# A change to a kernel

A Trainium2 kernel in raw Bass. Each change is traced through the code before it is run; then its result is given, and at the end why.

## The inputs

From the reference program:

~~~python
D_MODEL = 1024
BATCH = 1
SEQ = 256
DEPTH = 2
GRID_W = 64
CTX_LEN = 256
N_MIXERS = 4
Q_BLOCK = 128
ROPE_BASE = 10000.0
EPS = 1e-6
ADA_CHUNKS = 6
RET_HEADS = 4
RET_DK = D_MODEL // RET_HEADS
RET_DV = 2 * RET_DK
RET_CHUNK = 128
DIFF_HEADS = 8
DIFF_DH = D_MODEL // (2 * DIFF_HEADS)
DIFF_DV = 2 * DIFF_DH
NA_HEADS = 16
NA_DH = D_MODEL // NA_HEADS
NA_WIN_H = 8
NA_WIN_W = 16
MLA_HEADS = 16
MLA_Q_RANK = 256
MLA_KV_RANK = 128
MLA_NOPE = 64
MLA_ROPE = 32
MLA_V = 64
MLA_QK = MLA_NOPE + MLA_ROPE
FFN_HIDDEN = -(-8 * D_MODEL // (3 * 256)) * 256
N_MIXERS_2 = 2
D_FF = 4 * D_MODEL
CONV_WIDTH = 31
CONV_DIM = D_MODEL
MLSTM_INNER = 2 * D_MODEL
MLSTM_HEADS = 4
MLSTM_HEAD_DIM = MLSTM_INNER // MLSTM_HEADS
QKV_CONV_WIDTH = 5
CHUNK = 128
N_A = (DEPTH + 1) // 2
N_B = DEPTH // 2
ALPHA = (2 * DEPTH) ** 0.25
BETA = (8 * DEPTH) ** -0.25
LN_EPS = 1e-5
_drawn_inputs = setup_inputs
def setup_inputs(seed=0):
    out = dict(first_inputs(seed))
    for name, value in second_inputs(seed + 1).items():
        if name != "x":
            out[name + "_2"] = value
    return out
def setup_inputs(seed=0):
    import zlib
    import numpy as np
    out = dict(_drawn_inputs(seed))
    spreads = {}
    factors = {'ret_norm_g': 8.0,
     'diff_q_norm_g': 8.0,
     'diff_k_norm_g': 8.0,
     'diff_lambda': 8.0,
     'diff_subln_g': 24.052,
     'ada_b_2': 2.995,
     'conv_b_pw1_2': 8.0,
     'conv_b_dw_2': 8.0,
     'conv_ln_g_2': 35.719,
     'conv_ln_b_2': 41.824,
     'conv_b_pw2_2': 22.635,
     'ml_b_conv_2': 8.0,
     'ml_b_o_2': 26.115,
     'ml_gn_g_2': 28.546,
     'ml_skip_2': 28.586}
    for name, (base, spread) in spreads.items():
        noise = np.random.default_rng([zlib.crc32(name.encode()), seed]).standard_normal(out[name].shape)
        drawn = base * np.exp(spread * noise) if base else spread * noise
        out[name] = __import__('jax').numpy.asarray(drawn.astype(out[name].dtype))
    for name, factor in factors.items():
        out[name] = (out[name] * factor).astype(out[name].dtype)
    return out
~~~

## The kernel

This version passes the check below. Parts that the changes do not touch are left out, as marked.

~~~python
import math
from contextlib import ExitStack
import numpy as np
import concourse.bass as bass
from concourse import mybir
P = 128
D = 1024
LAT = 256
CTX = 256
TOK = LAT + CTX
DC = D // P
GRID_W = 64
# ... lines 13 to 17 left out
CONV_W, CONV_ROWS = 31, LAT // GRID_W
PE_TAPS = [14] + [10] * 6 + [15]
# ... lines 20 to 35 left out
ADA_TILES = 48
PHASES = [("ret_qk", 16), ("ret_v", 16), ("ret_g", 16), ("ret_out", 16), ("ffn0_in", 44), ("ffn0_out", 22),
# ... lines 38 to 51 left out
BANK_PHASES = [("ret_v", 4, 4), ("ret_out", 1, 8), ("ffn0_out", 1, 8), ("diff_out", 1, 8),
# ... lines 53 to 66 left out
SLOTS = 4
LOOKAHEAD = SLOTS - 1
ADA_FIRST = 16
CTX2_AT = 8
ADA_TENSOR = (3, 5, 7, 9, 11, 13, 15)
def _ada_at(n_tiles, n_ada, end):
    cuts = [n_ada * min(t, end) // end for t in range(n_tiles + 1)]
    return [range(a, b) for a, b in zip(cuts, cuts[1:])]
ADA_AT = {"ret_out": _ada_at(16, 16, 13), "ffn0_out": _ada_at(22, 22, 19)}
VEC_LAYOUT = [("ret_norm_g", 16), ("subln_g", 1), ("ada_b", 4 * ADA_TILES),
              ("decay", 8), ("b_pw1", 16), ("w_dw", 8 * CONV_W), ("b_dw", 8), ("conv_ln_g", 8),
              ("conv_ln_b", 8), ("b_pw2", 8), ("ln1_g", 16), ("ln1_b", 16), ("ln2_g", 16), ("ln2_b", 16),
# ... lines 79 to 146 left out
def program(nc, weights, ada, c_rows_d, x_t, ctx2_t, vecs_d, consts_d, ret_rope_d, ret_decay_d, diff_tab_d, lam_d,
# ... lines 148 to 153 left out
    MUL, ADD, SUB, MAX, MIN = ALU.mult, ALU.add, ALU.subtract, ALU.max, ALU.min
    ctx = ExitStack()
    with ctx:
# ... lines 157 to 165 left out
        H_AT, ARENA, TMP_AT, CONST_AT = 64 * K, 96 * K, 192 * K, 202 * K
# ... lines 167 to 171 left out
        MOD = at("mod", [P, 4 * 2 * ADA_TILES], CONST_AT + 1024)
        VECS = at("vecs", [P, N_VEC], CONST_AT + 1024 + 1536)
        FUSE_AT = CONST_AT + 1024 + 1536 + 4 * ((N_VEC + 7) // 8 * 8)
        FUSE = at("fuse", [P, 6 * DC], FUSE_AT)
# ... lines 176 to 183 left out
        AREA_B, AREA_E, AREA_F = (ada_area("b", H_AT), ada_area("e", ARENA + 44 * K), ada_area("f", ARENA + 64 * K))
        AREA_G = (at("ada_junk_g", [P, 1024], 48 * K), at("ada_ring_g", [P, 2, 1024], 52 * K),
                  at("ada_rows_g", [P, 2, 1024], ARENA + 88 * K))
        ADA_RAW = at("ada_first", [P, ADA_FIRST, 1024], ARENA)
# ... lines 188 to 247 left out
        def conv_rows(T, p, first, n=GRID_W):
            return T[:, p % CONV_RING, :].rearrange("p (r w) -> p r w", w=CONV_PITCH)[:, :, first:first + n]
# ... lines 250 to 315 left out
        PS = [ctx.enter_context(nc.psum_tensor(f"bank{i}", [P, 512], F32)) for i in range(8)]
        sems = {}
        def S(name):
            held = SHARED[name][0] if name in SHARED else name
            if held not in sems:
                sems[held] = ctx.enter_context(nc.semaphore(held))
            return sems[held]
# ... lines 323 to 326 left out
        def vec(name, c=0, n=1):
            return VECS[:, VEC[name] + c:VEC[name] + c + n]
        def mod(layer, chunk, c, stream):
            a = layer * 2 * ADA_TILES + (chunk * DC + c) * 2 + stream
            return MOD[:, a:a + 1]
# ... lines 332 to 350 left out
        def tiles(eng, total, body, f):
            n = total // body
            if n > 1:
                with eng.Fori(0, n) as i:
                    for s in range(body):
                        f(i * body + s, i, s)
            else:
                for s in range(n * body):
                    f(s, 0, s)
            for s in range(total - n * body):
                f(n * body + s, n, s)
        def bank_ready(eng, ph, o, group=0):
# ... lines 363 to 380 left out
        block = ctx.enter_context(nc.Block())
        @block.sync
        def _(sp):
            sp.dma_start(C_ROW, c_rows_d[0:1, 0:2, :]).then_inc(S("c_rows_in"), 16)
            sp.dma_start(ONE_ROW, consts_d[1][0:1, :]).then_inc(S("c_rows_in"), 16)
            for n in range(ADA_FIRST):
# ... lines 387 to 392 left out
            def load_ada(g, slot, area):
                sp.dma_start(area[1][:, slot, :], ada[g + ADA_FIRST]).then_inc(ada_full[slot], 16)
            def load_rows(layer, area):
                first = 0 if layer < 2 else 2
                sp.dma_start(area[2][:, :, :], c_spill[:, first:first + 2, :]).then_inc(S("c_rows_back"), 16)
            def first_ada(g, area):
                sp.wait_ge(S("ada_used"), g)
                for slot in range(2):
                    load_ada(g + slot, slot, area)
            def rows_and_ada(g, layer, area):
                sp.wait_ge(S("ada_used"), g)
                load_rows(layer, area)
                first_ada(g, area)
            def load_early_ada(ph, n_ada, g0, area, ahead=None):
                n0 = FIRST[ph] + SLOTS + LOOKAHEAD
                for t in range(COUNT[ph]):
# ... lines 409 to 413 left out
                    for a in ADA_AT[ph][t]:
                        if a < n_ada - 2:
                            sp.wait_ge(S("ada_used"), g0 + a + 1)
                            load_ada(g0 + a + 2, a % 2, area)
            def load_phase(ph, n_ada=0, g0=0, area=None, goes_on=False, at_tile=0):
                n0 = FIRST[ph] + SLOTS + LOOKAHEAD + at_tile
                total = COUNT[ph] - at_tile - (SLOTS + LOOKAHEAD if ph == PHASES[-1][0] else 0)
                if ph == "ffn0_in" and not at_tile:
                    total = n_ada
                paired = n_ada if goes_on or not n_ada else n_ada - 4
                def step(t, s, with_ada):
# ... lines 425 to 427 left out
                    if with_ada:
                        sp.wait_ge(S("ada_used"), t + (g0 + 1))
                        load_ada(t + (g0 + 2), s % 2, area)
                tiles(sp, paired, 4, lambda t, i, s: step(t, s, True))
                for t in range(paired, n_ada):
                    step(t, t, t < n_ada - 2)
                tiles(sp, total - n_ada, 4, lambda t, i, s: step(t + n_ada, s + n_ada, False))
# ... lines 435 to 446 left out
            rows_and_ada(32, 1, AREA_B)
            def next_rows():
                sp.wait_ge(S("ret_y_lo_done"), 16)
                load_rows(1, AREA_G)
            load_early_ada("ret_out", 16, 32, AREA_B, next_rows)
# ... lines 452 to 454 left out
            sp.wait_ge(S("ada_used"), 48)
            for slot in range(2):
                sp.wait_ge(S("raw_done"), DC + 4 + 2 * slot)
                load_ada(48 + slot, slot, AREA_G)
            load_phase("ffn0_in", 32, 48, AREA_G)
            rows_and_ada(80, 3, AREA_G)
            load_phase("ffn0_in", 12, 80, AREA_G, at_tile=32)
            sp.wait_ge(S("tile_done"), FIRST["ffn0_out"])
            rows_and_ada(92, 3, AREA_B)
            sp.dma_start(X[:, :, :], x_spill).then_inc(S("x_back"), 16)
            load_early_ada("ffn0_out", 22, 92, AREA_B)
# ... lines 466 to 474 left out
            rows_and_ada(120, 3, AREA_F)
            load_phase("mlp0a_in", 16, 120, AREA_F, goes_on=True)
            load_phase("mlp0a_out", 16, 136, AREA_F, goes_on=True)
            load_phase("mlp0b_in", 16, 152, AREA_F, goes_on=True)
            load_phase("mlp0b_out", 8, 168, AREA_F)
# ... lines 480 to 487 left out
        def _(pool):
# ... lines 489 to 501 left out
            pool.wait_ge(S("tile_done"), FIRST["ffn0_out"] + COUNT["ffn0_out"])
# ... lines 503 to 585 left out
        def _(pe):
# ... lines 587 to 704 left out
            def gemm_rows(ph, T, m, free, body=8, granted=0, upd0=None, half=None, ahead=LOOKAHEAD,
# ... lines 706 to 709 left out
                def tile(t, i, s):
                    slot, bank = (g0 + s) % SLOTS, s % 8
                    pe.wait_ge(S("w_lo_done"), t + (g0 + 1))
                    pe.wait_ge(S(free[s % kinds]), i * (body // kinds) + (granted + s // kinds + 1))
# ... lines 714 to 732 left out
                for s in range(ahead, body):
# ... lines 734 to 736 left out
                n = COUNT[ph] // body
                if n > 2:
                    with pe.Fori(1, n) as i:
                        for s in range(body):
                            tile(i * body + s, i, s)
                for t in range(n * body if n > 2 else body, COUNT[ph]):
                    tile(t, t // body, t % body)
# ... lines 744 to 790 left out
            for n in ADA_TENSOR:
# ... lines 792 to 799 left out
                for k in range(DC):
                    last = mm(PS[7][:, 2 * n:2 * n + 2], ADA_RAW[:, n, k * P:(k + 1) * P], vec("c_cols", 2 * k, 2),
# ... lines 802 to 840 left out
            def ret_values(h, t):
# ... lines 842 to 846 left out
                for n, (a, v) in enumerate(keys):
# ... lines 848 to 886 left out
            half_cols("ffn0_out", FHI, FLO, "f_lo_done", 0, None, 1, 1, lambda i: rms_steps(i, 2, 1))
# ... lines 888 to 1040 left out
            def conv_taps(p):
# ... lines 1042 to 1048 left out
                for j in range(PE_TAPS[p]):
                    first = CONV_W - PE_TAPS[p] + j
                    last = split_mm(out, (CDHI[:, p % 2, j, :], CDLO[:, p % 2, j, :]),
                                    (conv_rows(CHI, p, first), conv_rows(CLO, p, first)),
# ... lines 1053 to 1135 left out
            def mlp(j, T, q, m, xbase):
# ... lines 1137 to 1140 left out
                for n, (ph_in, ph_out, done) in enumerate(MLP_PARTS[j]):
# ... lines 1142 to 1210 left out
            def gate_products(n, pair, bank, rows, first, last):
                for f in pair:
                    for half, cols in STREAMS:
                        at = 64 * half + 32 * (f % 2)
                        ins = mm(PS[bank][at:at + 16, L_COLS], w_gate(n, f), rows(f)[:, cols], start=first, stop=last)
# ... lines 1216 to 1284 left out
            def gate_rows(k):
# ... lines 1286 to 1288 left out
                if k in (8, 9):
# ... lines 1290 to 1293 left out
                    for g in range(2):
                        mm(PS[6 + g][0:36, cols], vec("gate_sel", 36 * g, 36)[part, :], GT[part, :],
# ... lines 1296 to 1359 left out
            for h in range(ML_HEADS):
# ... lines 1361 to 1365 left out
                dens = [(n, d, t, i, j, i == len(keys) - 1) for n, (d, t, keys) in enumerate(parts)
                        for i, j in enumerate(keys)]
# ... lines 1368 to 1374 left out
                for n, (d, t, keys) in enumerate(parts):
# ... lines 1376 to 1378 left out
                    for i, j in enumerate(keys):
# ... lines 1380 to 1401 left out
            for n, bank in enumerate((0, 2, 1, 3)):
# ... lines 1403 to 1436 left out
        def _(act):
# ... lines 1438 to 1440 left out
            def hi(n, slot, first=False):
                act.wait_ge(raw_full[slot], raw_full_value(n, slot))
                if not first:
                    act.wait_ge(S("tile_done"), n - LOOKAHEAD)
                f(WHI[:, slot, :], RAW[:, slot, :], ACT.Copy).then_inc(S("w_hi_done"), 1)
            def hi_ahead(ph, t, s):
                n0 = FIRST[ph] + LOOKAHEAD
                hi(t + n0, (n0 + s) % SLOTS, first=isinstance(t, int) and t + n0 < SLOTS)
# ... lines 1449 to 1458 left out
            def std(q, T, bank, ln=0):
                act.wait_ge(S("sq_used"), DC * (q + 1))
                f(tmp(2, T), PS[bank][:, 0:T], ACT.Sqrt, scale=1.0 / D, bias=vec("eps", ln)).then_inc(S("std_done"), 1)
# ... lines 1462 to 1485 left out
            def lat_root(bank, j, ln):
                act.wait_ge(S("lat_used"), N("lat_used", DC * (j + 1)))
                f(tmp(2)[:, L_COLS], PS[bank][:, L_COLS], ACT.Sqrt, scale=1.0 / D, bias=vec("eps", ln))\
                    .then_inc(S("lat_std"), 1)
            def ctx_root(q, ln):
                act.wait_ge(S("sq_used"), sq_at(q) + DC)
                f(tmp(2)[:, C_COLS], PS[3][:, C_COLS], ACT.Sqrt, scale=1.0 / D, bias=vec("eps", ln))\
# ... lines 1493 to 1539 left out
            def shifts(layer, first):
                return lambda c, st: mod(layer, first, c, st)
# ... lines 1542 to 1559 left out
            f(vec("c_cols", 0, 2 * DC), vec("c_cols", 0, 2 * DC), ACT.Silu).then_inc(S("silu_c_done"), 1)
# ... lines 1561 to 1564 left out
            for n in range(LOOKAHEAD):
                hi(n, n, first=True)
# ... lines 1567 to 1594 left out
            def ret_exps(h):
                if h:
                    act.wait_ge(S("decay_used"), h)
                for n, col in enumerate((h, 4 + h, h, 4 + h)):
# ... lines 1599 to 1649 left out
            def ffn(layer, T, q, m, x0):
# ... lines 1651 to 1681 left out
                if layer == 0:
                    weights_only("ffn0_out")
# ... lines 1684 to 1699 left out
            def d_roots(g, part):
                act.wait_ge(S("dtok_sum"), 4 * g + 2 * part + 2)
                cols = d_root(g, 2 * part, 2)
                f(cols, cols, ACT.Sqrt, scale=1.0 / DIFF_DH, bias=vec("eps", 0)).then_inc(S("dtok_std"), 1)
# ... lines 1704 to 1789 left out
            f(WDHI[:, :], vec("w_dw", 0, 8 * CONV_W), ACT.Copy).then_inc(S("conv_w_hi_done"), 1)
            ffn(1, LAT, 3, 3, 16)
            h_hi(4, LAT, shifts(2, 0))
            def conv_diag(p):
                if p >= 2:
                    act.wait_ge(S("conv_pe_done"), p - 1)
                for j in range(PE_TAPS[p]):
                    tap = p * CONV_W + CONV_W - PE_TAPS[p] + j
                    f(CDHI[:, p % 2, j, :], IDENT[:, :], ACT.Copy, scale=vec("w_dw", tap))
# ... lines 1799 to 1801 left out
            for t in range(16):
# ... lines 1803 to 1806 left out
                if t % 2 == 0:
# ... lines 1808 to 1810 left out
                    f(tmp(3 + p % 2), PS[3 * (p % 2)][:, :], ACT.Sigmoid, bias=vec("b_pw1", 8 + p))\
                        .then_inc(S("pw1_gate_free"), 1)
                else:
# ... lines 1814 to 1819 left out
                    for j in range(ACT_TAPS):
                        acc = CACC[:, 2 * (p % 2) + j, :].rearrange("p (r w) -> p r w", w=GRID_W)
                        f(acc, conv_rows(CIN, p, j), ACT.Identity, scale=vec("w_dw", p * CONV_W + j),
                          bias=vec("b_dw", p) if j == 0 else 0.0).then_inc(S("conv_first"), 1)
                    if p + 1 < DC:
                        conv_diag(p + 1)
            def cz_squares(first, last):
                for i in range(first, last):
# ... lines 1828 to 1831 left out
            def cz_root(st):
                cols = STREAMS[st][1]
                act.wait_ge(S("sq_used"), sq_at(4) + DC * (st + 1))
                f(tmp(2)[:, cols], PS[CZ_BANKS[st]][:, L_COLS], ACT.Sqrt, scale=1.0 / D, bias=vec("eps", 1))\
# ... lines 1836 to 1843 left out
            for s, (c, cols) in enumerate(CZ_STEPS):
# ... lines 1845 to 1848 left out
                own(f(z, CZ[:, c, cols], ACT.Silu, scale=vec("conv_ln_g", c), bias=vec("conv_ln_b", c)))
# ... lines 1850 to 1852 left out
            def mlp(j, T, q, m, ln):
# ... lines 1854 to 1856 left out
                for n, (ph, ph_out, done) in enumerate(MLP_PARTS[j]):
# ... lines 1858 to 1886 left out
                for t in range(2):
                    act.wait_ge(S("tok_var"), N("tok_var", t + 1))
                    f(ZCOL[:, t, 2:3], ZCOL[:, t, 1:2], ACT.Sqrt, bias=vec("eps", 1)).then_inc(S("tok_std"), 1)
# ... lines 1890 to 1903 left out
            def x_conv(k):
# ... lines 1905 to 1909 left out
                f(XC[:, k, 0:LAT], M_ACC[:, 0:LAT], ACT.Silu, bias=vec("ml_b_conv", k))
                f(XC[:, k, LAT:TOK], M_ACC[:, ML_CTX:ML_CTX + CTX], ACT.Silu, bias=vec("ml_b_conv", k))\
# ... lines 1912 to 2047 left out
            def down_root(t):
                act.wait_ge(S("down_var"), N("down_var", t + 1))
                f(ZCOL[:, t, 2:3], ZCOL[:, t, 1:2], ACT.Sqrt, bias=vec("eps", 1)).then_inc(S("down_std"), 1)
# ... lines 2051 to 2057 left out
                return PS[4 + 2 * t + c // 4][:, c % 4 * P:(c % 4 + 1) * P]
            def first_hi(b):
                act.wait_ge(S("zn_turned"), N("zn_turned", b + 1))
                for c in range(4 * b, 4 * b + 4):
                    last = f(HHI[:, c, 0:P], turned(0, c), ACT.Identity, scale=fused_gain(c), bias=fused_shift(c, 0))
                last.then_inc(S("f0_hi"), 1)
            down_root(0)
            down_normed(0)
            first_hi(0)
            down_root(1)
            down_normed(1)
            first_hi(1)
            hi_ahead("down", 15, 15)
            for g in range(4):
                act.wait_ge(S("f1_raw"), N("f1_raw", g + 1))
                f(HHI[:, 2 * g:2 * g + 2, P:LAT], FRAW[1][:, 2 * g:2 * g + 2, :], ACT.Copy).then_inc(S("f1_hi"), 1)
            mlp(1, LAT, 7, 7, 3)
        @block.vector
        def _(dve):
            V = nc.vector
            own = Chain(dve, S("dve_own"))
            def lo(n, slot):
                dve.wait_ge(S("w_hi_done"), n + 1)
                V.tensor_tensor(WLO[:, slot, :], RAW[:, slot, :], WHI[:, slot, :].bitcast(F32), SUB)\
                    .then_inc(S("w_lo_done"), 1)
            def lo_ahead(ph, t, s):
                n0 = FIRST[ph] + LOOKAHEAD
                lo(t + n0, (n0 + s) % SLOTS)
            def whole_ahead(ph, t):
                n = t + FIRST[ph] + LOOKAHEAD
                slot = n % SLOTS
                dve.wait_ge(S("w_hi_done"), n + 1)
# ... lines 2090 to 2113 stand in the diff
                def both(t, i, s):
                    lo_ahead(ph, t, s)
# ... lines 2116 to 2129 stand in the diff
                row, turned = tmp(2)[:, cols], tmp(3)[:, cols]
                own(V.transpose(turned, row))
                col = turned.rearrange("p (b c) -> p b c", c=32)[:, :, 0:1]
                own(V.reciprocal(col, col))
                own(V.transpose(row, col.broadcast_to([P, col.shape[1], 32])))
            def inverse_std(q, T):
                dve.wait_ge(S("std_done"), q + 1)
                inverse_row(slice(0, T))
            def modulate(m, T, scale, shift, normed=True, weight_low=None):
                for c in range(DC + 1):
                    if c < DC:
                        if c >= 4:
                            dve.wait_ge(S("h_lo_done"), m * DC + c - 3)
                        for st, cols in streams(T):
                            if normed:
                                last = V.scalar_tensor_tensor(hbuf(c)[:, cols], X[:, c, cols], scale(c, st),
                                                              tmp(2)[:, cols], MUL, MUL)
                            else:
                                last = V.tensor_scalar(hbuf(c)[:, cols], X[:, c, cols], scale(c, st), None, MUL)
                        last.then_inc(S("raw_done"), 1)
                    g = c - 1
                    if g >= 0:
                        dve.wait_ge(S("h_hi_done"), m * DC + g + 1)
                        for st, cols in streams(T):
                            low = HLO[:, g, cols] if T == TOK else HHI[:, g, C_COLS]
                            last = V.scalar_tensor_tensor(low, hbuf(g)[:, cols], shift(g, st),
                                                          HHI[:, g, cols].bitcast(F32), ADD, SUB)
                        last.then_inc(S("h_lo_done"), 1)
                    if weight_low and c < DC:
                        weight_low(c)
            def mods(layer, first):
                return (lambda c, st: mod(layer, first + 1, c, st)), (lambda c, st: mod(layer, first, c, st))
# ... lines 2162 to 2308 left out
            for n in range(ADA_FIRST):
# ... lines 2310 to 2312 left out
                own(ada_product(n, ADA_RAW[:, n, :], AREA_A))
            inverse_std(0, TOK)
            dve.wait_ge(S("ada_pe_done"), N("ada_pe_done", 1))
            def every_other(x):
                return x[:, 4:2 * ADA_FIRST].rearrange("p (a b) -> p a b", b=4)[:, :, 2:4]
            own(V.tensor_copy(every_other(MOD), every_other(PS[7])))
            dve.wait_ge(S("vecs_in"), 16)
            ada_finish(0, ADA_FIRST)
# ... lines 2321 to 2332 left out
            for t in range(16):
# ... lines 2334 to 2342 left out
                ada_tile(t, 0, t, 16, 0, AREA_A)
# ... lines 2344 to 2347 left out
            for g in range(4):
                if g:
                    rv_copies(g - 1)
                for k in range(4):
                    lo_ahead("ret_v", 4 * g + k, 4 * g + k)
                    ada_tile(4 * g + k, 0, 4 * g + k, 16, 16, AREA_A)
            rv_copies(3)
            dve.wait_ge(S("ada_used"), 32)
            ada_finish(ADA_FIRST, 48)
            dve.wait_ge(S("qk_rope_done"), 16)
            log_sigmoid(0, vec("decay", 0, 8), *LS_RET, LG)
# ... lines 2359 to 2409 left out
            for h in range(RET_HEADS):
                if h + 1 < RET_HEADS:
                    ret_decay(h + 1)
                if h == 0:
                    dve.wait_ge(S("rg_free"), 15 + 9)
                    V.tensor_scalar(RG[:, 15, :], RG[:, 15, :], vec("ret_norm_g", 15), None, MUL)\
# ... lines 2416 to 2440 left out
                ret_lo(c)
            dve.wait_ge(S("ret_y_done"), 16)
            for c in range(12, 16):
                ret_lo(c)
            rows_back(1)
            early_ada("ret_out", 16, 32, AREA_B, 48, 64)
            def ffn(layer, T, q, m, x0):
                if layer == 0:
                    rms_halves("ret_out", q, m, 0, 0, 0, 2, *mods(layer, 3))
                else:
                    inverse_std(q, T)
                    modulate(m, T, *mods(layer, 3))
                ph = f"ffn{layer}_in"
                fhi, flo = (FHI, FLO) if layer == 0 else (FHI1, FLO1)
                def tile(t, i, s, t0=0):
                    p = i * 4 + (s // 2 + t0 // 2)
                    raw, gate = tmp(s // 2 % 2, T), tmp(3 + s // 2 % 2, T)
                    if layer == 1:
                        dve.wait_ge(S("tile_done"), t + (FIRST[ph] + 1))
                        if s % 2 == 0:
                            halves_sum(gate, PS[s]).then_inc(S("ffn1_a_free"), 1)
                            lo_ahead(ph, t + 1, s + 1)
                            return
                        halves_sum(raw, PS[s]).then_inc(S("ffn1_g_free"), 1)
                        dve.wait_ge(S("ffn1_g_free"), p + 5)
                        dve.wait_ge(S("f1_silu"), p + N("f1_silu", 1))
                        V.tensor_tensor(raw, raw, gate, MUL).then_inc(S("f1_product"), 1)
                        if not isinstance(t, int) or t < COUNT[ph] - 1:
                            lo_ahead(ph, t + 1, s + 1)
                        dve.wait_ge(S("f_hi_done"), p + (FFN_C + 1))
                        V.tensor_tensor(flo[:, p, 0:T], raw, fhi[:, p, 0:T].bitcast(F32), SUB)\
# ... lines 2472 to 2478 stand in the diff
                        V.tensor_tensor(raw, PS[s % 8][:, 0:T], gate, MUL).then_inc(S("ffn0_g_free"), 1)
                        dve.wait_ge(S("f_hi_done"), p + 1)
                        V.tensor_tensor(flo[:, p, 0:T], raw, fhi[:, p, 0:T].bitcast(F32), SUB)\
                            .then_inc(S("f_lo_done"), 1)
                        dve.wait_ge(S("f_lo_done"), p + 1)
                if layer == 0:
                    rows_back(2)
                    tiles(dve, 32, 8, tile)
# ... lines 2487 to 2493 stand in the diff
                    lo_ahead(ph, 0, 0)
                    tiles(dve, COUNT[ph], 8, tile)
                    scale, shift = mods(2, 0)
                    dve.wait_ge(S("x_in"), 16)
                    for t in range(FFN_C):
                        if t < FFN_C - 1:
                            lo_ahead("ffn1_out", t, t)
                        if t == 2:
                            rows_back(5)
                        if 2 <= t < 8:
                            ada_tile(t - 2, 0, t - 2, 6, 114, AREA_E)
                        if t == 9:
                            dve.wait_ge(S("ada_used"), 120)
                            ada_finish(128, 136)
                        c = t - CTX2_AT
                        if 0 <= c < DC:
                            V.tensor_scalar(hbuf(c)[:, C_COLS], X[:, c, C_COLS], scale(c, 1), None, MUL)\
                                .then_inc(S("c4_raw"), 1)
                        if 1 <= c <= DC:
                            dve.wait_ge(S("c4_hi"), N("c4_hi", c))
                            V.scalar_tensor_tensor(HLO[:, c - 1, C_COLS], hbuf(c - 1)[:, C_COLS], shift(c - 1, 1),
                                                   HHI[:, c - 1, C_COLS].bitcast(F32), ADD, SUB)
                    def lat_low(c):
                        dve.wait_ge(S("h_hi_done"), 4 * DC + c + 1)
                        V.scalar_tensor_tensor(HLO[:, c, L_COLS], hbuf(c)[:, L_COLS], shift(c, 0),
                                               HHI[:, c, L_COLS].bitcast(F32), ADD, SUB).then_inc(S("h_lo_done"), 1)
                    for c in range(DC):
                        bank_ready(dve, "ffn1_out", c)
                        V.scalar_tensor_tensor(X[:, c, L_COLS], PS[c][:, L_COLS], mod(1, 5, c, 0), X[:, c, L_COLS], MUL, ADD)\
                            .then_inc(S("x_upd"), 1)
                        if c == 1:
# ... lines 2525 to 2535 left out
            rms_halves("ffn0_out", 2, 2, 1, 8, 0, 5, *mods(1, 0), d_low)
            dve.wait_ge(S("diff_tab_in"), 32)
            for n, factor in enumerate((-DIFF_DH ** -0.5, 1.0)):
# ... lines 2539 to 2590 left out
            own(V.tensor_scalar(DCOL[:, 1:2], vec("subln_g"), 1.0 - LAMBDA_INIT, None, MUL))
# ... lines 2592 to 2674 left out
            V.tensor_tensor(WDLO[:, :], vec("w_dw", 0, 8 * CONV_W), WDHI[:, :].bitcast(F32), SUB)\
# ... lines 2676 to 2678 left out
            def conv_input(p):
# ... lines 2680 to 2683 left out
                V.scalar_tensor_tensor(rows[:, :, CONV_PAD:CONV_PAD + GRID_W], a, vec("b_pw1", p), g, ADD, MUL)
                V.scalar_tensor_tensor(rows[:, CONV_ROWS:CONV_ALL - 1, CONV_PAD + GRID_W:CONV_PITCH],
                                       a[:, CONV_ROWS + 1:CONV_ALL, 0:CONV_PAD], vec("b_pw1", p),
                                       g[:, CONV_ROWS + 1:CONV_ALL, 0:CONV_PAD], ADD, MUL)
                V.scalar_tensor_tensor(rows[:, CONV_ROWS + 1:CONV_ALL, 0:CONV_PAD],
                                       a[:, CONV_ROWS:CONV_ALL - 1, edge:GRID_W], vec("b_pw1", p),
# ... lines 2690 to 2698 left out
            for p in range(DC):
# ... lines 2700 to 2709 left out
                for j in range(ACT_TAPS, CONV_W - PE_TAPS[p]):
                    acc = (acc0, acc1)[j % 2].rearrange("p (r w) -> p r w", w=GRID_W)
                    x_j, w_j = conv_rows(CIN, p, j), vec("w_dw", p * CONV_W + j)
# ... lines 2713 to 2715 left out
                    own.at += 1
                    ins.then_inc(S("dve_own"), 1)
                    if j > ACT_TAPS:
                        dve.wait_ge(S("dve_own"), own.at - 1)
                dve.wait_ge(S("dve_own"), own.at)
                own(V.tensor_tensor(acc0, acc0, acc1, ADD))
                if p == DC - 1:
                    lo_ahead("pw1", t, t)
                dve.wait_ge(S("conv_pe_done"), p + 1)
                V.tensor_tensor(CZ[:, p, :], acc0, PS[3 * (p % 2) + 2][:, :], ADD).then_inc(S("conv_z_done"), 1)
            dve.wait_ge(S("conv_z_done"), 8)
            dve.wait_ge(S("ln_sum_done"), 1)
            for _, cols in STREAMS:
                own(V.tensor_scalar(tmp(2)[:, cols], PS[6][:, cols], 1.0 / D, None, MUL))
                for c in range(DC):
                    V.tensor_tensor(CZ[:, c, cols], CZ[:, c, cols], tmp(2)[:, cols], SUB).then_inc(S("z_centered"), 1)
            dve.wait_ge(S("z_centered"), 2 * DC)
            def cz_inverse(st):
                dve.wait_ge(S("std_done"), std_at(4) + st + 1)
                inverse_row(STREAMS[st][1])
            cz_inverse(0)
            for s in range(len(CZ_STEPS) + 2):
                if s == OPENING:
                    cz_inverse(1)
                if s < len(CZ_STEPS):
                    c, cols = CZ_STEPS[s]
                    V.tensor_tensor(CZ[:, c, cols], CZ[:, c, cols], tmp(2)[:, cols], MUL).then_inc(S("cz_norm"), 1)
                if s >= 2:
                    c, cols = CZ_STEPS[s - 2]
                    dve.wait_ge(S("cz_hi_done"), s - 1)
                    V.tensor_tensor(HLO[:, c, cols], tmp(s % 2)[:, cols], HHI[:, c, cols].bitcast(F32), SUB)\
# ... lines 2747 to 2764 stand in the diff
                    lo_ahead("pw2", 2, 2)
                for st, cols in STREAMS:
                    g = mod(2, 2, c, st)
                    own(V.tensor_tensor(FUSE[:, 0:1], vec("b_pw2", c), g, MUL))
                    last = V.tensor_scalar(X[:, c, cols], X[:, c, cols], ALPHA, FUSE[:, 0:1], MUL, ADD)
                    own(last)
            norm_gains("ln1_g", "ln1_b", 0, 2, 3)
            for t in range(3, COUNT["pw2"] - 2):
                lo_ahead("pw2", t, t)
            def tok_sum(z, g, t, half, rest):
                z = z[:, t, half, :]
                own(V.tensor_tensor(halves(z), halves(PS[2 * t + half][:, :]), gate_row(g, half), MUL))
                own(V.tensor_tensor(z, z, rest, ADD))
            def tok_stats(z, t, half):
                own(V.bn_stats(ZSTAT[:, t, 6 * half:6 * half + 6], z[:, t, half, :]))
            def turned(t, half):
                return PS[4 + 2 * t + half][:, :]
            def tok_var(t):
                V.bn_aggr(ZCOL[:, t, 0:2], ZSTAT[:, t, :]).then_inc(S("tok_var"), 1)
            def tok_centered(t, half):
                z = ZTOK[:, t, half, :]
                V.scalar_tensor_tensor(z, z, ZCOL[:, t, 0:1], LNROWS[:, 2, 512 * half:512 * half + 512], SUB, MUL)
            def tok_out(t, half):
                z = ZTOK[:, t, half, :]
                V.scalar_tensor_tensor(z, z, ZCOL[:, t, 3:4], LNROWS[:, 3, 512 * half:512 * half + 512], MUL, ADD)\
                    .then_inc(S("tok_out"), 1)
            def tok_rstd(t):
                dve.wait_ge(S("tok_std"), N("tok_std", t + 1))
                own(V.reciprocal(ZCOL[:, t, 3:4], ZCOL[:, t, 2:3]))
            def tok_norm():
                for t in range(2):
# ... lines 2796 to 2843 left out
            def norm_modulate(ln, q, m, T, half):
                f_gain, f_bias = FUSE[:, 0:2 * DC], FUSE[:, 2 * DC:4 * DC]
                def gain_of(c, st):
                    return f_gain[:, 2 * c + st:2 * c + st + 1]
                def bias_of(c, st):
                    return f_bias[:, 2 * c + st:2 * c + st + 1]
                ph, n, gate = half
                ln_halves(ph, q, m, n, ln, 2, gate, gain_of, bias_of)
            def keep_x(c, T):
                own(V.tensor_tensor(X[:, c, 0:T], X[:, c, 0:T], tmp(2, T), MUL))
                a_gain, a_bias = FUSE[:, 4 * DC:5 * DC], FUSE[:, 5 * DC:6 * DC]
                own(V.tensor_scalar(X[:, c, 0:T], X[:, c, 0:T], a_gain[:, c:c + 1], a_bias[:, c:c + 1], MUL, ADD))
            def weights_and_keep(ph, T, n_ada, g0, area, first_banks):
                for t in range(COUNT[ph]):
                    lo_ahead(ph, t, t)
                    if t == COUNT[ph] - 1:
                        first_banks()
                    if t < n_ada:
                        ada_tile(t, 0, t, SLOTS, g0, area)
                    if 4 <= t < 4 + DC:
                        keep_x(t - 4, T)
            def mlp(j, T, q, m, ln, x0):
                layer = 2 + j
                if j:
                    down_features()
                    lo_ahead("down", 15, 15)
                else:
                    norm_modulate(ln, q, m, T, ("pw2", 2, 2))
                for n, (ph, ph_out, done) in enumerate(MLP_PARTS[j]):
                    before = done + 8 * (2 * j + n)
                    def tile(t, i, s):
                        raw, r = tmp(s % 2, T), tmp(3 + s % 2, T)
                        if j:
                            dve.wait_ge(S("tile_done"), t + (FIRST[ph] + 1))
                            halves_sum(r, PS[s]).then_inc(S("m_relu_done"), 1)
                            dve.wait_ge(S("m_relu_done"), t + (done + 1))
                            dve.wait_ge(S("mlp_free"), t + (before + 7))
                            V.scalar_tensor_tensor(raw, r, 0.0, r, MAX, MUL).then_inc(S("m_sq_done"), 1)
                            if not isinstance(t, int) or t < COUNT[ph] - 1:
# ... lines 2883 to 2889 stand in the diff
                    if j == 0 and n == 0:
                        rows_back(6)
                    if j:
                        lo_ahead(ph, 0, 0)
                    tiles(dve, COUNT[ph] - 8 * j, 8, tile)
                    for t in range(COUNT[ph] - 8 * j, COUNT[ph]):
                        tile(t, t // 8, t % 8)
                    if j == 0 and n == 0:
                        dve.wait_ge(S("ada_used"), 136)
                        ada_finish(136, 144)
                        weights_and_keep(ph_out, T, 16, 136, AREA_F,
                                         lambda: residual(ph_out, T, layer, 5, x0, range(LOOKAHEAD)))
# ... lines 2902 to 2911 stand in the diff
                    else:
                        dve.wait_ge(S("ln_rows_in"), N("ln_rows_in", 16))
                        for t in range(COUNT[ph_out] - LOOKAHEAD):
                            lo_ahead(ph_out, t, t)
                            if 4 <= t < 8:
                                mlp_residual((t - 4) // 2, t % 2)
                            if t == 18:
                                dve.wait_ge(S("tile_done"), FIRST[ph_out] + MLP_HALF_C)
                            if t in (18, 21):
                                tok_sum(ZTOK, 1, t // 3 - 6, 0, ZD[:, t // 3 - 6, 0, :])
                            if t in (19, 22):
                                tok_stats(ZTOK, t // 3 - 6, 0)
                    if j == 0 and n == 0:
                        residual(ph_out, T, layer, 5, x0, range(LOOKAHEAD, DC))
                if j == 0:
                    norm_modulate(ln + 1, q + 1, 6, T, (ph_out, 3, 5))
                else:
                    tok_norm()
            mlp(0, TOK, 5, 5, 1, 40)
            for n in range(COUNT["up"]):
                kind, t = UP[n]
                if n + LOOKAHEAD < COUNT["up"] and UP[n + LOOKAHEAD][0] == "g":
                    whole_ahead("up", n)
                else:
                    lo_ahead("up", n, n)
                if kind == "x":
                    dve.wait_ge(S("up_hi_done"), t + 1)
                    V.tensor_tensor(XMLO[:, t, :], PS[t % 4][:, :], XMHI[:, t, :].bitcast(F32), SUB)\
                        .then_inc(S("up_free"), 1)
                elif kind == "z" and t >= DC:
                    keep_x(t - DC, LAT)
            dve.wait_ge(S("tile_done"), FIRST["up"] + COUNT["up"])
            V.tensor_copy(GSUM[0:64, :], PS[4][0:64, :]).then_inc(S("g_copied_dve"), 1)
            def gate_add(n, mms, bank):
                dve.wait_ge(S("gate_mm"), mms)
                part = PS[bank][:, L_COLS]
                if n == 0:
                    ins = V.tensor_scalar(GT, part, vec("b_gate"), None, ADD)
# ... lines 2950 to 2953 left out
            def conv_chunk(k):
# ... lines 2955 to 2960 left out
                for j in range(ML_TAPS):
                    x_j, w_j = M_PAD[:, j:j + ML_OUT], vec("ml_w_conv", k * ML_TAPS + j)
# ... lines 2963 to 2978 left out
            def x_skip(k):
                dve.wait_ge(S("xc_lo_done"), k + 1)
                last = V.tensor_scalar(XC[:, k, 0:LAT], XC[:, k, 0:LAT], vec("skip", k), None, MUL)
# ... lines 2982 to 3168 left out
                ml_probs(h)
                if h:
                    ml_out(h - 1)
                    if h + 1 < ML_HEADS:
                        ml_args(h + 1)
            gn_var(range(3))
            gn_rstd(0, range(3))
            gn_normed(0, range(3))
            ml_out(ML_HEADS - 1)
            dve.wait_ge(S("z_back"), 16)
            dve.wait_ge(S("xcl_back"), N("xcl_back", 16))
            def y_chunk(c):
                y = tmp(c % 4, LAT)
                if c >= 4:
                    dve.wait_ge(S("ml_y_lo"), c - 3)
                dve.wait_ge(S("hn_tr"), c + 1)
                V.scalar_tensor_tensor(y, PS[4 + c % 4][:, 0:LAT], vec("gn_g", c), XCL[:, c, :], MUL, ADD)\
                    .then_inc(S("ml_y_done"), 1)
                dve.wait_ge(S("ml_y_done"), c + 1)
                V.tensor_tensor(y, y, MZ2[:, c, :], MUL).then_inc(S("ml_y_raw"), 1)
            y_chunk(0)
            y_chunk(1)
            ml_last_stats(ML_HEADS - 1)
            gn_var(range(3, 4))
            y_chunk(2)
            gn_rstd(1, range(3, 4))
            gn_normed(1, range(3, 4))
            for c in range(3, 8):
                y_chunk(c)
            for t in range(COUNT["down"] - 1):
                lo_ahead("down", t, t)
                if t < 4:
# ... lines 3201 to 3207 stand in the diff
                    dve.wait_ge(S("g_copied"), N("g_copied", 4))
                if t in (9, 11):
                    tok_sum(ZD, 0, t // 2 - 4, 0, turned(t // 2 - 4, 0))
                if t in (10, 12):
                    tok_stats(ZD, t // 2 - 5, 0)
            dve.wait_ge(S("down_tok"), N("down_tok", 1))
            down_norm(0)
            dve.wait_ge(S("tile_done"), FIRST["down"] + COUNT["down"])
            down_norm(1)
            mlp(1, LAT, 7, 7, 3, 64)
def _rope_angles(quarter):
    inv = np.power(np.float32(10000.0), -np.arange(quarter, dtype=np.float32) / np.float32(quarter))
    pos = np.arange(LAT)
    row = (pos // GRID_W).astype(np.float32)
    col = (pos % GRID_W).astype(np.float32)
    return row[None, :] * inv[:, None], col[None, :] * inv[:, None]
def _constants():
    f32 = np.float32
    p = np.arange(P)
    ident = np.eye(P, dtype=f32)
    ones = np.ones((P, P), f32)
    tri_f = (p[None, :] >= p[:, None]).astype(f32)
    tri_b = (p[None, :] <= p[:, None]).astype(f32)
    consts = np.stack([ident, ones, tri_f, tri_b])
    ret_rope = np.zeros((P, 2, 2, LAT), f32)
    for par, ang in enumerate(_rope_angles(RET_DK // 4)):
        ret_rope[:, 0, par] = np.cos(np.concatenate([ang, ang]))
        ret_rope[:, 1, par] = np.sin(np.concatenate([ang, -ang]))
    j = (np.arange(2) * P)[None, :, None] + p[:, None, None]
    i = np.arange(LAT)[None, None, :]
    ret_decay = np.stack([np.maximum(i - j, 0), np.maximum(j - i, 0), i >= j, i <= j,
# ... lines 3239 to 3262 left out
def kernel(**inputs):
# ... lines 3264 to 3292 left out
    x_t = np.concatenate([tokens(a["x"][0]), tokens(a["ctx"][0])], axis=2)
# ... lines 3294 to 3302 left out
    named = {
# ... lines 3304 to 3306 left out
        "ada_b": np.concatenate([_chunks(a["ada_b"][0]), _chunks(a["ada_b"][1]), _chunks(a["ada_b_2"][0]),
# ... lines 3308 to 3315 left out
        "ln1_g": _chunks(a["ln1_g_2"].reshape(-1)), "ln1_b": _chunks(a["ln1_b_2"].reshape(-1)),
# ... lines 3317 to 3350 left out
~~~

## The check

Each version is built for the chip and then run in the instruction-level simulator with its race detector on. The run must end, and the outputs must be finite and agree with the reference within bounds. A version can fail by a data race, a semaphore race, a deadlock, NaN or inf, wrong values, a read of memory that it has not written, or a refusal by the build. The simulator fills memory that was never written with NaN and refuses most reads of bytes that still belong to an earlier tile. The race detector takes semaphore waits and drains, with what follows from them, as order. Queue order serves between TensorE's matmuls and transposes, except in the row-tile case below; on another engine it does not order a compute instruction's write after an earlier compute instruction's read, whatever the distance. It also counts as data races, when nothing orders them, two engines on one PSUM bank and 32-partition quadrant, reads included; two matmuls from different row tiles of one tiling mode into one bank and quadrant; and two Pool instructions in which different Q7 cores both read or both write the same 16 partitions, the cores being counted from each operand's start partition. A wait on an engine's compute instruction covers its earlier compute instructions. Most reads of SBUF or PSUM bytes last written under another tensor's name are refused, padding included.

## Change 1, to the kernel above

~~~diff
--- before.py
+++ after.py
@@ -2090,24 +2090,25 @@
                 V.tensor_copy(WFULL[:, slot, 512:1024], RAW[:, slot, 512:1024]).then_inc(S("w_lo_done"), 1)
             def halves_sum(out, bank):
                 return V.tensor_reduce(out, bank[:, :].rearrange("p (a n) -> p n a", a=2), axis=AX.X, op=ADD)
-            def ada_product(a, tile, area):
+            def ada_product(a, tile, area, used=(0, 1)):
                 junk, _, rows = area
-                for st in range(2):
+                for st in used:
                     ins = V.scalar_tensor_tensor(junk[:, :] if st == 0 else tile, tile, 1.0, rows[:, st, :], MUL, MUL,
                                                  accum_out=MOD[:, bass.ds(a * 2 + st, 1)])
                 return ins
-            def ada_tile(t, i, s, body, g0, area):
+            def ada_tile(t, i, s, body, g0, area, used=(0, 1)):
                 dve.wait_ge(ada_full[s % 2], i * (8 * body) + 16 * ((g0 + s) // 2 + 1))
                 if g0 or not isinstance(t, int) or t:
                     dve.wait_ge(S("ada_used"), t + g0)
-                ada_product(t + (g0 + ADA_FIRST), area[1][:, s % 2, :], area).then_inc(S("ada_used"), 1)
-            def ada_finish(a0, a1):
-                for st in range(2):
-                    own(V.tensor_tensor(MOD[:, 2 * a0 + st:2 * a1:2], MOD[:, 2 * a0 + st:2 * a1:2],
-                                        vec("ada_b", a0, a1 - a0), ADD))
-                for a in range(a0, a1, DC):
-                    if a // DC % 6 in (1, 4):
-                        own(V.tensor_scalar(MOD[:, 2 * a:2 * (a + DC)], MOD[:, 2 * a:2 * (a + DC)], 1.0, None, ADD))
+                ada_product(t + (g0 + ADA_FIRST), area[1][:, s % 2, :], area, used).then_inc(S("ada_used"), 1)
+            def ada_finish(a0, a1, ctx=None):
+                for st, (b0, b1) in enumerate(((a0, a1), ctx or (a0, a1))):
+                    own(V.tensor_tensor(MOD[:, 2 * b0 + st:2 * b1:2], MOD[:, 2 * b0 + st:2 * b1:2],
+                                        vec("ada_b", b0, b1 - b0), ADD))
+                    for a in range(b0, b1, DC):
+                        if a // DC % 6 in (1, 4):
+                            scales = MOD[:, 2 * a + st:2 * (a + DC):2]
+                            own(V.tensor_scalar(scales, scales, 1.0, None, ADD))
             def rows_back(n):
                 dve.wait_ge(S("c_rows_back"), 16 * n)
             def weights_only(ph, n_ada=0, g0=0, area=None, less=0):
@@ -2116,14 +2117,14 @@
                     ada_tile(t, i, s, SLOTS, g0, area)
                 tiles(dve, n_ada, SLOTS, both)
                 tiles(dve, COUNT[ph] - less - n_ada, SLOTS, lambda t, i, s: lo_ahead(ph, t + n_ada, s + n_ada))
-            def early_ada(ph, n_ada, g0, area, a0, a1):
+            def early_ada(ph, n_ada, g0, area, *finish):
                 for t in range(COUNT[ph] - 1):
                     lo_ahead(ph, t, t)
                     for a in ADA_AT[ph][t]:
                         ada_tile(a, 0, a, n_ada, g0, area)
                         if a == n_ada - 1:
                             dve.wait_ge(S("ada_used"), g0 + n_ada)
-                            ada_finish(a0, a1)
+                            ada_finish(*finish)
             def last_weight(ph):
                 lo_ahead(ph, COUNT[ph] - 1, COUNT[ph] - 1)
             def inverse_row(cols):
@@ -2472,7 +2473,7 @@
                             .then_inc(S("f_lo_done"), 1)
                         return
                     lo_ahead(ph, t + t0, s + t0)
-                    ada_tile(t, i, s, 8, 48 + t0, AREA_G)
+                    ada_tile(t, i, s, 8, 48 + t0, AREA_G, (0, 1) if t0 else (0,))
                     if s % 2:
                         dve.wait_ge(S("tile_done"), t + (FIRST[ph] + t0 + 1))
                         dve.wait_ge(S("ffn0_a_free"), p + 5)
@@ -2487,7 +2488,7 @@
                     rows_back(3)
                     tiles(dve, 12, 8, lambda t, i, s: tile(t, i, s, 32))
                     rows_back(4)
-                    early_ada("ffn0_out", 22, 92, AREA_B, 64, 128)
+                    early_ada("ffn0_out", 22, 92, AREA_B, 64, 128, (96, 128))
                     dve.wait_ge(S("x_back"), N("x_back", 16))
                     return
                 else:
@@ -2747,18 +2748,19 @@
                         .then_inc(S("cz_lo_done"), 1)
                 if s == 8:
                     lo_ahead("pw2", 0, 0)
-            def norm_gains(g, b, j, layer, first):
+            def norm_gains(g, b, j, layer, first, used=(0, 1)):
                 a = layer * 2 * ADA_TILES
                 sc, sh = (MOD[:, a + 2 * DC * k:a + 2 * DC * (k + 1)] for k in (first + 1, first))
                 gain, bias = vec(g, 8 * j, DC), vec(b, 8 * j, DC)
                 f_gain, f_bias = FUSE[:, 0:2 * DC], FUSE[:, 2 * DC:4 * DC]
                 a_gain, a_bias = FUSE[:, 4 * DC:5 * DC], FUSE[:, 5 * DC:6 * DC]
-                for st in range(2):
+                for st in used:
                     V.tensor_tensor(f_gain[:, st::2], sc[:, st::2], gain, MUL)
                     V.tensor_tensor(f_bias[:, st::2], sc[:, st::2], bias, MUL)
                 V.tensor_scalar(a_gain, gain, ALPHA, None, MUL)
                 own(V.tensor_scalar(a_bias, bias, ALPHA, None, MUL))
-                own(V.tensor_tensor(f_bias, f_bias, sh, ADD))
+                for st in used:
+                    own(V.tensor_tensor(f_bias[:, st::2], f_bias[:, st::2], sh[:, st::2], ADD))
             lo_ahead("pw2", 1, 1)
             for c in range(DC):
                 if c == 4:
@@ -2883,7 +2885,7 @@
                                 lo_ahead(ph, t + 1, s + 1)
                             return
                         lo_ahead(ph, t, s)
-                        ada_tile(t, i, s, 8, 120 + 32 * n, AREA_F)
+                        ada_tile(t, i, s, 8, 120 + 32 * n, AREA_F, (0,) if n else (0, 1))
                         dve.wait_ge(S("m_relu_done"), t + (done + 1))
                         dve.wait_ge(S("mlp_free"), t + (before + 7))
                         V.tensor_tensor(raw, r, r, MUL).then_inc(S("m_sq_done"), 1)
@@ -2902,10 +2904,10 @@
                     elif j == 0:
                         def both(t, i, s):
                             lo_ahead(ph_out, t, s)
-                            ada_tile(t, i, s, SLOTS, 168, AREA_F)
+                            ada_tile(t, i, s, SLOTS, 168, AREA_F, (0,))
                         tiles(dve, 8, SLOTS, both)
                         dve.wait_ge(S("ada_used"), 176)
-                        ada_finish(144, 192)
+                        ada_finish(144, 192, (144, 160))
                         norm_gains("ln2_g", "ln2_b", 0, 3, 0)
                         for t in range(8, COUNT[ph_out] - 2):
                             lo_ahead(ph_out, t, t)
@@ -3201,7 +3203,7 @@
                     y_chunk(8 + 2 * t)
                     y_chunk(9 + 2 * t)
                 if t == 5:
-                    norm_gains("ln1_g", "ln1_b", 1, 3, 3)
+                    norm_gains("ln1_g", "ln1_b", 1, 3, 3, (0,))
                 if t == 9:
                     dve.wait_ge(S("tile_done"), FIRST["down"] + MLC // 2)
                     dve.wait_ge(S("x_turned"), N("x_turned", 1))
~~~

### Trace

1. The hunks, in order.
- `ada_product(..., used=(0, 1))` and `ada_tile(..., used)`: the stream loop over MOD columns 2a+st becomes selectable. It touches junk, the ring tile, MOD and `ada_used`.
- `ada_finish(a0, a1, ctx=None)`: stream 1 gets its own tile range, and the +1 on scale chunks becomes one strided instruction per stream. It touches MOD and `dve_own`.
- `early_ada(..., *finish)`: passes its arguments through.
- `ffn0_in`: the 32 tiles with t0=0 use stream 0 only; the 12 tiles with t0=32 use both.
- `early_ada("ffn0_out", ..., 64, 128, (96, 128))`.
- `norm_gains(..., used)`: FUSE writes per stream, with the `sh` add split.
- mlp0 `_in`: both streams for n=0, stream 0 for n=1.
- mlp0b_out: stream 0, with `ada_finish(144, 192, (144, 160))`.
- `norm_gains("ln1_g", "ln1_b", 1, 3, 3, (0,))` in the down phase.

2. Which tile each call computes. `a = t + g0 + ADA_FIRST`, with ADA_FIRST = 16.
- ffn0_in, t0=0, g0=48: a = 64 (t=0), 80 (t=16), 95 (t=31), stream 0 only.
- t0=32, g0=80: a = 96..107, both.
- ffn0_out, 22 tiles, g0=92: a = 108..129, both by default.
- ffn1_out, 6 tiles, g0=114: a = 130..135, both.
- mlp0a_in, g0=120: 136..151, both. mlp0a_out through `weights_and_keep`, g0=136: 152..167, both.
- mlp0b_in, g0=120+32=152: 168..183, stream 0. mlp0b_out, g0=168: 184..191, stream 0.
Stream 1 is therefore never written for tiles 64..95 and 168..191. Those MOD bytes remain unwritten, so any read of them is NaN.

3. Does `ada_finish` read any of them? It reads MOD in place. Call (64,128,(96,128)): stream 0 covers 64..127 and stream 1 covers 96..127, all computed. It runs at a == 21, after `ada_used >= 114`, that is, after tile 129. (128,136) covers 128..135, both computed after `ada_used >= 120`. (136,144) follows `ada_used >= 136`, when tiles to 151 are in. (144,192,(144,160)) follows `ada_used >= 176`; stream 0 is complete, and stream 1 144..159 lies inside the computed 144..167. Calls (0,16), (16,48) and (48,64) take `ctx or (a0, a1)`. No unwritten column is read.

4. Are the scale chunks still right? The test is `a // DC % 6 in (1, 4)`. Range 64..127 gives chunks 8..15: 10 (4) and 13 (1) get +1. For stream 1, 96..127 gives 12..15: 13 gets it. Chunk 16 (128..135, 4) gets it in both streams. Range 144..191 gives 19 and 22; stream 1 gets 19. Each `b0` is a multiple of 8. `MOD[:, 2*a+st:2*(a+DC):2]` has 8 columns, such as 208, 210, ..., 222 for a=104, st=0, so the two streams together equal the old 16-column range. Nothing is added twice, because no range repeats.

5. Is the bias add completed before the +1 reads it? Each goes through `own(...)`. The hand-written form in the convolution loop shows the meaning: `own.at += 1`, `ins.then_inc(S("dve_own"), 1)`, then a wait. Chain's body is left out, but code such as `own(V.reciprocal(col, col))` followed by a transpose of that column uses it as a completed step. The new instructions are each wrapped, outside any Fori, so the static count advances exactly once per executed increment. The loops built by `tiles` contain no `ada_finish` and no `norm_gains`. The parameter name `ctx` hides the ExitStack only inside `ada_finish`, where it is not used.

6. The single-stream product. With `used=(0,)`, `ins` is the st=0 instruction, which writes junk and accumulates MOD[2a]. The `ada_used` increment moves to it. At t=0 of ffn0_in the wait is `ada_used >= 48`, at t=1 49, at t=31 79. The next junk write waits for the previous one, which closes write after write on junk. Is the ring reload still safe? SP waits `ada_used >= t + g0 + 1` before `load_ada`, and that increment now comes from the only reader of the slot. The in-place write of the tile by st=1 has gone, so a slot has one fewer access and its reload has fewer hazards. Counts per tile remain one, so SP's waits at 80, 92, 120 and 152 are met as before.

7. Do the rows match? Tiles 64..95 belong to layer 1, and the t0=32 tiles start layer 2 after `rows_back(3)`. The row index is st, unchanged. A row that is loaded and left unread does no harm.

8. Who reads layer 1, stream 1, chunks 2..5 (tiles 64..95)? `rms_halves("ffn0_out", ..., *mods(1, 0), ...)` reads layer 1 chunks 0 and 1, tiles 48..63, computed in `ret_out` with both streams. VectorE's `ffn` at layer 1 calls `modulate(m, T, *mods(layer, 3))`, which loops over `streams(T)`. For LAT the low output is `HHI[:, g, C_COLS]`, 256 columns into the ctx half, so a second stream there would overwrite the first; LAT must yield stream 0 only. ScalarE's counterpart is `ffn(1, LAT, ...)` too. The residual reads `mod(1, 5, c, 0)`. The chunk 2 gate after `diff_out` is in lines left out; the stream it takes is not shown. The ctx columns that layer 2 uses come from `X[:, c, C_COLS]` at `CTX2_AT` with `mods(2, 0)`, and `ctx2_t` is a separate input, so layer 1's ctx result appears to be unneeded.

9. Layer 2, stream 1. `scale(c, 1)` and `shift(c, 1)` read chunks 0 and 1, tiles 96..111, finished. `mod(2, 2, c, st)` reads 112..119, finished. `norm_gains(..., 2, 3)` reads 120..135. The residual with chunk 5 reads 136..143, computed in mlp0a_in, where n=0 gives `(0, 1)`. All are present in both streams. The closure's `n` is used within its own iteration, so the late binding does not matter.

10. Layer 3. `norm_gains("ln2_g", "ln2_b", 0, 3, 0)` has both streams and reads tiles 144..159, finished in both. In the down phase, `norm_gains(..., 3, 3, (0,))` reads chunks 3 and 4 at stream 0: tiles 168..183. Its stream-1 FUSE columns keep the previous gains, which were written, so even a whole-range read of FUSE would be finite. The shown user is `fused_shift(c, 0)` with `fused_gain(c)`, into `HHI[:, c, 0:P]`, which is latent only. The old unsliced `sh` add would have read unwritten stream-1 columns; the new add slices by `st`. The `gate_row` preparation from chunks 2 and 5 is left out; whether it takes stream-0 columns alone is not shown. The tokens there are the 256 latent ones.

11. Order inside `norm_gains`. The f_bias products are not chained, but `own(... a_bias ...)` follows them and its wait covers earlier instructions. The add for st=0 then reads finished data, and the st=1 add touches other columns and is also covered. Operands such as `f_bias[:, st::2]` are strided fp32 SBUF columns of 8 elements, a form the multiplications already write; all inputs start at partition 0, so the quadrant warning in the Trainium skill's "VectorE: DVE Perf Modes" page does not apply.

12. Weighing. No increment count that another engine is shown to use changes, no address moves, and each visible stream-1 read falls in 48..63 or 96..159, all written and finished. The riskiest new access is a stream-1 read of layer 3 after mlp0b. It closes for the gains with `for st in used` and `sh[:, st::2]`; the remaining exposure is the unseen gate readers of layers 1 and 3, which would give NaN if they swept both streams. The forecast is that the version passes.

Verdict before the run: it passes the check (chance of passing: 90 in 100).

### Result

The version passed the check.

## Why change 1 passed

A near version read memory that it had not written, or went out of bounds:

~~~text
RuntimeError: Attempt to read data for sbuf tensor mod_59 (id: 16) accessed memory that's uninitialized
~~~

From that version to this one:

~~~diff
--- before.py
+++ after.py
@@ -2749,5 +2749,5 @@
                 if s == 8:
                     lo_ahead("pw2", 0, 0)
-            def norm_gains(g, b, j, layer, first):
+            def norm_gains(g, b, j, layer, first, used=(0, 1)):
                 a = layer * 2 * ADA_TILES
                 sc, sh = (MOD[:, a + 2 * DC * k:a + 2 * DC * (k + 1)] for k in (first + 1, first))
@@ -2755,10 +2755,11 @@
                 f_gain, f_bias = FUSE[:, 0:2 * DC], FUSE[:, 2 * DC:4 * DC]
                 a_gain, a_bias = FUSE[:, 4 * DC:5 * DC], FUSE[:, 5 * DC:6 * DC]
-                for st in range(2):
+                for st in used:
                     V.tensor_tensor(f_gain[:, st::2], sc[:, st::2], gain, MUL)
                     V.tensor_tensor(f_bias[:, st::2], sc[:, st::2], bias, MUL)
                 V.tensor_scalar(a_gain, gain, ALPHA, None, MUL)
                 own(V.tensor_scalar(a_bias, bias, ALPHA, None, MUL))
-                own(V.tensor_tensor(f_bias, f_bias, sh, ADD))
+                for st in used:
+                    own(V.tensor_tensor(f_bias[:, st::2], f_bias[:, st::2], sh[:, st::2], ADD))
             lo_ahead("pw2", 1, 1)
             for c in range(DC):
@@ -3203,5 +3204,5 @@
                     y_chunk(9 + 2 * t)
                 if t == 5:
-                    norm_gains("ln1_g", "ln1_b", 1, 3, 3)
+                    norm_gains("ln1_g", "ln1_b", 1, 3, 3, (0,))
                 if t == 9:
                     dve.wait_ge(S("tile_done"), FIRST["down"] + MLC // 2)
~~~

The place most easily broken is the layer 3 read of stream 1 after the `mlp0b` phases. `ada_tile(..., (0,) if n else (0, 1))` and `ada_tile(t, i, s, SLOTS, 168, AREA_F, (0,))` leave stream 1 of tiles 168..191 unwritten, and `ada_finish(144, 192, (144, 160))` keeps off them. `norm_gains("ln1_g", "ln1_b", 1, 3, 3, (0,))` covers chunks 3 and 4 of layer 3, tiles 168..183. Its `for st in used` then multiplies only `sc[:, 0::2]`, and the bias add takes only `sh[:, st::2]`.

The near version has the same skipped products but `for st in range(2)` and a whole-range `sh` add. Likely its first bad read is `sc[:, 1::2]` in the st=1 multiply, ahead of the `sh` add. The message names only `mod_59`, uninitialized, and the differing lines are all in `norm_gains` and its down-phase call. The deciding rule is the check's: no read of memory that the version has not written. Before the change both streams of every tile were computed, so the two-stream form was safe.

The sliced add is ordered after the products by `own(V.tensor_scalar(a_bias, ...))`, since a wait on an engine's compute instruction covers its earlier compute instructions.

On a chip. No chip run of this version is shown, and a pass in the simulator leaves that open.

The trace in hindsight. Step 10 decided it, naming tiles 168..183 at stream 0 and the old `sh` add; it passed over the earlier `sc` multiply.

Step 12 is false in "each visible stream-1 read falls in 48..63 or 96..159": the calls `ada_finish(0, ADA_FIRST)` and `ada_finish(ADA_FIRST, 48)` also read stream 1 of tiles 0..47, all outside the skipped ranges.

Steps 2 ("any read of them is NaN") and 12 ("would give NaN") are false: the run refused the read with an uninitialized-memory error.

Steps 8, 10 and 12 rested on left-out lines for the gates of layers 1 and 3, step 5 on Chain's left-out body. The pass settles that no reader in this kernel touches the skipped columns.

To carry over. When a change stops computing one interleaved half of a table, list every reader of those columns, in-place finishing steps and whole-range slices included, and check that each now strides over the written half alone.
